# Hybrid transformer block: attention, mLSTM, output projection and mixture of experts

A Trainium2 kernel in Tile, and a series of changes to it. Each change is traced through the code, then its result is given.

The kernel projects a scaled input with float32r matmuls whose operands are split into high and low parts, and interleaves attention work from `Filler` queues. The output projection runs as two loops of eight blocks, `tg` by `nb`. The first takes `mix_d` tiles 0 to 7, adds `x` and stores partial sums to `pa_d`, while `mlstm` is stepped in between; the second takes tiles 8 to 15 and adds `pa_d`. Four `acc` banks of `psA` hold a block's sums, `psB` serves the tags `s` and `t`, and GpSimd scales each weight tile by the gate row `g1b`. Tiles of one tag share a fixed number of slots, and the framework derives all waits from the order of reads and writes in the code.

## The inputs

The reference program's inputs, by name, type and shape:

~~~text
x: float32 [1, 1024, 2048]
c: float32 [1, 2048]
w_ada: float32 [1, 2048, 12288]
b_ada: float32 [1, 12288]
w_in: float32 [1, 2048, 4624]
b_gates: float32 [1, 4, 4]
q_gain: float32 [1, 128]
k_gain: float32 [1, 128]
sink: float32 [1, 8]
m_gain: float32 [1, 1024]
w_out: float32 [1, 2048, 2048]
w_router: float32 [1, 2048, 16]
w_gate: float32 [1, 16, 2048, 1024]
w_up: float32 [1, 16, 2048, 1024]
w_down: float32 [1, 16, 1024, 2048]
~~~

## The kernel

This version passes the check below. Parts that the changes do not touch are left out, as marked.

~~~python
import math
from contextlib import ExitStack, nullcontext
import numpy as np
import concourse.bass as bass
import concourse.tile as tile
from concourse import mybir
from concourse._compat import with_exitstack
F32 = mybir.dt.float32
F32R = mybir.dt.float32r
BF = mybir.dt.bfloat16
I32 = mybir.dt.int32
AF = mybir.ActivationFunctionType
OP = mybir.AluOpType
AX = mybir.AxisListType
PSUM = bass.MemoryType.PSUM
D = 2048
S = 1024
DH = 128
KT = D // 128
NT = S // 128
IN_W = 4624
AQ, AK, AV, MQ, MK, MV, MO, MG = 0, 1024, 1280, 1536, 2048, 2560, 3584, 4608
EPS = 1e-6
QSCALE = DH ** -0.5
BIG = 1e30
RING = 14
RB = 1
XTB = 2
XTL = 1
XRB = 4
LATE = 3
GROUPS = ((0, 4), (4, 6), (6, 8))
XL = 2
XB = ["acc", "acc", "t", "acc"]
PACE, PACEQ = 1.75, 0.5
YB = 5
NLO = 3
def _dram(nc, name, shape, dt=F32):
    return nc.dram_tensor(name, shape, dt, kind="Internal").ap()
def view(ap, offset, dims):
    return bass.AP(tensor=ap.tensor, offset=ap.offset + offset, ap=dims)
class Filler:
    def __init__(self):
        self.queue = []
    def add(self, gen):
        self.queue.append(gen)
    def step(self, n=1):
        while n and self.queue:
            try:
                next(self.queue[0])
                n -= 1
            except StopIteration:
                self.queue.pop(0)
    def drain(self):
        while self.queue:
            self.step()
@with_exitstack
def tile_kernel(ctx: ExitStack, tc: tile.TileContext, x, c, w_ada, b_ada, w_in, b_gates, q_gain, k_gain, sink,
                m_gain, w_out, w_router, w_gate, w_up, w_down, cosT, sinT, ident_in, near, after, out):
    nc = tc.nc
    x = x.rearrange("b s d -> (b s) d")
    out = out.rearrange("b s d -> (b s) d")
    w_ada, w_in, w_out, w_router = (t.rearrange("l a b -> (l a) b") for t in (w_ada, w_in, w_out, w_router))
    w_gate, w_up, w_down = (t.rearrange("l e a b -> (l e) a b") for t in (w_gate, w_up, w_down))
    qT_d = _dram(nc, "qT_d", (8, 128, S))
    kT_d = _dram(nc, "kT_d", (2, 128, S))
# ... lines 67 to 70 left out
    smo_d = _dram(nc, "smo_d", (8, 128, S))
    mix_d = _dram(nc, "mix_d", (16, 128, S))
    gate_d = _dram(nc, "gate_d", (16, S))
    mod_d = _dram(nc, "mod_d", (4, D))
# ... lines 75 to 78 left out
    al_d = _dram(nc, "al_d", (64, 1))
    pa_d = _dram(nc, "pa_d", (S, D))
    x1p_d = _dram(nc, "x1p_d", (S, D))
    consts = ctx.enter_context(tc.tile_pool(name="consts", bufs=1))
    mc_cm = tc.tile_pool(name="mixconsts", bufs=1)
    mc = mc_cm.__enter__()
    wp_cm = tc.tile_pool(name="wp", bufs=3)
    wp = wp_cm.__enter__()
    psA = ctx.enter_context(tc.tile_pool(name="psA", bufs=4, space=PSUM))
    psB = ctx.enter_context(tc.tile_pool(name="psB", bufs=2, space=PSUM))
    def rsqrt(dst, src, tmp):
        nc.scalar.activation(tmp, src, AF.Ln)
        nc.scalar.activation(dst, tmp, AF.Exp, scale=-0.5)
        nc.vector.tensor_mul(tmp, dst, dst)
        nc.vector.tensor_mul(tmp, tmp, src)
        nc.vector.tensor_scalar(tmp, tmp, -0.5, 1.5, op0=OP.mult, op1=OP.add)
        nc.vector.tensor_mul(dst, dst, tmp)
    def bank(tag="s", pool=None, dt=F32):
        pool = pool or (psA if tag == "acc" else psB)
        return pool.tile([128, 512], dt, name=tag, tag=tag)
    ident = consts.tile([128, 128], F32, name="ident")
    nc.scalar.dma_start(ident, ident_in)
    ones = consts.tile([128, 128], F32, name="ones")
    nc.vector.memset(ones, 1.0)
    cols = mc.tile([128, 108], F32, name="cols")
    b_col = cols[:, 0:96]
    sc1p = [mc.tile([128, 4], F32, name=f"sc1p{u}") for u in range(4)]
    sh1 = mc.tile([128, 16], F32, name="sh1")
    csil = mc.tile([128, 16], F32, name="csil")
    qg = mc.tile([128, 2], F32, name="qg")
    kg = mc.tile([128, 2], F32, name="kg")
    mean = mc.tile([128, 2], F32, name="mean")
    nc.vector.memset(mean, 0.0)
    for i in range(2):
        nc.vector.memset(mean[64 * i:64 * i + 64, i:i + 1], 1.0 / DH)
    gb = mc.tile([128, 1], F32, name="gb")
    nc.vector.memset(gb, 0.0)
    maskA = mc.tile([128, 384], F32, name="maskA")
    sinkb = mc.tile([128, 8], F32, name="sinkb")
    craw = mc.tile([128, 16], F32, name="craw")
    nc.gpsimd.dma_start(craw, view(c, 0, [[16, 128], [1, 16]]))
    ce = mc.tile([128, 16], F32, name="ce")
# ... lines 121 to 124 left out
    rows = mc.tile([108, 128], F32, name="rows")
    nc.gpsimd.dma_start(rows[0:96], view(b_ada, 0, [[128, 96], [1, 128]]))
    for i, t in enumerate((q_gain, k_gain)):
        nc.gpsimd.dma_start(rows[96 + 2 * i:98 + 2 * i].rearrange("x (h d) -> x h d", h=2),
                          view(t, 0, [[64, 2], [0, 2], [1, 64]]))
    nc.gpsimd.dma_start(rows[100:108], view(m_gain, 0, [[128, 8], [1, 128]]))
    pt = bank("t")
    nc.tensor.transpose(pt[:, 0:108], rows, ident[0:108, 0:108])
    nc.vector.tensor_copy(cols, pt[:, 0:108])
    nc.vector.tensor_scalar(qg, cols[:, 96:98], QSCALE, None, op0=OP.mult)
    nc.vector.tensor_copy(kg, cols[:, 98:100])
    ada_fill, att_fill = Filler(), Filler()
    nc.scalar.preload_act_table_set("natural_log_exp_and_others")
    hp = tc.tile_pool(name="hp", bufs=1)
    hpool = hp.__enter__()
    hh4 = [hpool.tile([128, 4, S], F32R, name=f"hh{i}") for i in range(4)]
    hl4 = [hpool.tile([128, 4, S], F32R, name=f"hl{i}") for i in range(4)]
    hh, hl = ([t[i // 2][:, 2 * (i % 2):2 * (i % 2) + 2] for i in range(8)] for t in (hh4, hl4))
    def ada_unit(pool, u, rows_at_once, eng, alu):
        acc = pool.tile([128, 512], F32, name="ada_acc", bufs=2 if pool is ae else 1)
        for j0 in range(0, 16, rows_at_once):
            t = pool.tile([128, rows_at_once, 512], F32, name="ada_w")
            eng.dma_start(t, view(w_ada, j0 * 6 * D + u * 512,
                                  [[16 * 6 * D, 128], [6 * D, rows_at_once], [1, 512]]))
            for j in range(rows_at_once):
                k = j0 + j
                if k == 0:
                    alu.tensor_scalar(acc, t[:, j], csil[:, 0:1], None, op0=OP.mult)
                else:
                    alu.scalar_tensor_tensor(acc, t[:, j], csil[:, k:k + 1], acc, op0=OP.mult, op1=OP.add)
            yield None
        yield acc
    def ada_col(pool, u, dst, bcol, plus, rows_at_once, eng, ps=None, alu=nc.vector):
        acc = None
        for acc in ada_unit(pool, u, rows_at_once, eng, alu):
            if acc is None:
                yield
        ps = bank("t") if ps is None else ps
        for b in range(4):
            nc.tensor.matmul(ps[:, b:b + 1], acc[:, b * 128:(b + 1) * 128], ones[:, 0:1], start=True, stop=True)
        nc.vector.scalar_tensor_tensor(dst, ps[:, 0:4], plus, bcol, op0=OP.add, op1=OP.add)
        yield
    def ada_row(pool, u, rows_at_once, eng):
        col = pool.tile([128, 4], F32, name="ada_c", bufs=2)
        yield from ada_col(pool, u, col, b_col[:, 4 * u:4 * u + 4], 0.0, rows_at_once, eng)
        ps = bank("t")
        nc.tensor.transpose(ps[0:4, 0:128], col, ident)
        row = pool.tile([4, 128], F32, name="ada_r", bufs=2)
        nc.vector.tensor_copy(row, ps[0:4, 0:128])
        eng.dma_start(view(mod_d, (u - 8) * 512, [[128, 4], [1, 128]]), row)
        yield
    ae_cm = tc.tile_pool(name="adae", bufs=3, side="right")
    ae = ae_cm.__enter__()
    ps_scale = bank("s")
    with tc.tile_pool(name="xp", bufs=1, side="right") as xp:
        epsc = xp.tile([128, 1], F32, name="epsc")
        nc.vector.memset(epsc, EPS)
        def x_scale(i):
            xt = xp.tile([128, D], F32, name="xt", tag="xt", bufs=4)
            nc.sync.dma_start(xt, x[i * 128:(i + 1) * 128, :])
            dg = xp.tile([128, 128], F32, name="dg", tag="dg", bufs=3)
            ss = xp.tile([128, 5], F32, name="ss", tag="ss", bufs=4)
            for q in range(2):
                sq = wp.tile([128, 1024], BF, name="ev", tag="ev", bufs=2)
# ... lines 189 to 211 left out
    ap_cm = tc.tile_pool(name="adap", bufs=2)
    ap = ap_cm.__enter__()
    bp_cm = tc.tile_pool(name="bias", bufs=1)
    bp = bp_cm.__enter__()
    gcol = mc.tile([128, 3, 64], F32, name="gcol")
    alb = mc.tile([128, 64], F32, name="alb")
    def gate_prep(pool):
        F, B = slice(0, 32), slice(32, 64)
        def t64(name, n=128, bufs=1):
            return pool.tile([64, n], F32, name=name, tag=name, bufs=bufs)
# ... lines 222 to 232 left out
        def scan(cur, op):
            s = 1
            while s < 128:
                nxt = t64("gs", bufs=2)
                nc.vector.tensor_tensor(nxt[F, s:], cur[F, s:], cur[F, :128 - s], op)
                nc.vector.tensor_copy(nxt[F, :s], cur[F, :s])
                nc.vector.tensor_tensor(nxt[B, :128 - s], cur[B, :128 - s], cur[B, s:], op)
                nc.vector.tensor_copy(nxt[B, 128 - s:], cur[B, 128 - s:])
                cur, s = nxt, 2 * s
            return cur
# ... lines 243 to 248 left out
        M = scan(a, OP.max)
# ... lines 250 to 292 left out
    def paired(t, x, put):
        return t.rearrange("p (x h d) -> p x h d" if put else "p (h x d) -> p x h d", x=2, h=2)[:, x]
    def split(raw, kt, width, scale, perm=False):
        n = raw.shape[1]
        hi = wp.tile([128, n, width], F32R, name="w_hi", tag="w_hi")
        lo = wp.tile([128, n, width], F32R, name="w_lo", tag="w_lo")
# ... lines 299 to 302 left out
        for j in range(n):
            k = kt + j
            s = scale[k // 4][:, k % 4:k % 4 + 1]
            r, h, l = raw[:, j, :width], hi[:, j], lo[:, j]
            parts = [(r, h, l)]
            if perm:
                parts = [(paired(r, x, False), paired(h, x, True), paired(l, x, True)) for x in range(2)]
            for r, h, l in parts:
                nc.scalar.mul(h, r, s)
                nc.vector.scalar_tensor_tensor(l, r, s, h, op0=OP.mult, op1=OP.subtract)
        return hi, lo
    def bias_step(accv, raw, kt):
        for j in range(raw.shape[1]):
            s = sh1[:, kt + j:kt + j + 1]
            if kt + j == 0:
                nc.vector.tensor_scalar(accv, raw[:, j], s, None, op0=OP.mult)
            else:
                nc.vector.scalar_tensor_tensor(accv, raw[:, j], s, accv, op0=OP.mult, op1=OP.add)
    def load_w(pool, col0, width, kt, n, name, bufs=None):
        raw = pool.tile([128, n, width], F32, name=name, tag=name, bufs=bufs)
        nc.sync.dma_start(raw, view(w_in, kt * 128 * IN_W + col0, [[IN_W, 128], [128 * IN_W, n], [1, width]]))
        return raw
    def bias_cols(accv, nsub, perm=False):
        if perm:
            acc0, accv = accv, bp.tile([128, 256], F32, name="accq", tag="accq", bufs=1)
            for x in range(2):
                nc.scalar.copy(paired(accv, x, True), paired(acc0, x, False))
        ps = bank("t")
        for sub in range(nsub):
            nc.tensor.matmul(ps[:, sub:sub + 1], accv[:, sub * 128:(sub + 1) * 128], ones[:, 0:1],
                             start=True, stop=True)
        col = bp.tile([128, 2], F32, name="bcol", tag="bcol", bufs=4)
        nc.scalar.copy(col[:, 0:nsub], ps[:, 0:nsub])
        return col
    def mm3(ps, ah, al, bh, bl, start, stop):
        nc.tensor.matmul(ps, ah, bh, start=start, stop=False)
        nc.tensor.matmul(ps, ah, bl, start=False, stop=False)
        return nc.tensor.matmul(ps, al, bh, start=False, stop=stop)
    def accv_tile(width):
        t = bp.tile([128, 512], F32, name="accv", tag="accv", bufs=2)
        return t[:, 0:width]
    def block_T(col0, evac, shifted=True, before=None, pace=PACE, perm=False):
        nsub = 2
        accs = [[bank("acc") for _ in range(2)] for _ in range(nsub)]
        accv = accv_tile(nsub * 128) if shifted else None
        col = None
        for kk in range(8):
            kt = 2 * kk
# ... lines 351 to 353 left out
            if shifted:
                bias_step(accv, raw, kt)
                if kk == 7:
                    col = bias_cols(accv, nsub, perm)
            hi, lo = split(raw, kt, nsub * 128, sc1p, perm)
            for sub in range(nsub):
                for half in range(2):
                    for j in range(2):
                        cs = slice(sub * 128, (sub + 1) * 128)
                        ts = slice(half * 512, (half + 1) * 512)
                        mm3(accs[sub][half], hi[:, j, cs], lo[:, j, cs], hh[kk][:, j, ts], hl[kk][:, j, ts],
                            kt + j == 0, kt + j == KT - 1)
# ... lines 366 to 370 left out
    def ev_tile():
        return wp.tile([128, 512], F32, name="ev", tag="ev", bufs=2)
    def block_N(col0, dst):
        accv = accv_tile(512)
        brow = bp.tile([128, 512], F32, name="brow", tag="brow", bufs=1)
# ... lines 376 to 398 left out
    def keep(base):
        def evac(sub, half, ps, col):
            o = ev_tile()
            nc.scalar.copy(o, ps)
            nc.scalar.dma_start(raw_d[base + 2 * sub + half], o)
        return evac
    def scale_unit(kk):
        if kk % 2 == 0:
            u = kk // 2
            for _ in ada_col(ae, 4 + u, sc1p[u], b_col[:, 16 + 4 * u:20 + 4 * u], 1.0, 2, nc.sync, ps_scale[:, 4 * u:4 * u + 4]):
                pass
# ... lines 410 to 413 left out
    with tc.tile_pool(name="early", bufs=1, side="right") as ep:
        graw = ep.tile([128, KT, 16], F32, name="graw")
        nc.scalar.dma_start(graw, view(w_in, MG, [[IN_W, 128], [128 * IN_W, KT], [1, 16]]))
        zero = ep.tile([128, 128], F32, name="zero")
        nc.gpsimd.memset(zero, 0.0)
        gw = ep.tile([128, KT, 128], F32R, name="gw")
# ... lines 420 to 438 left out
    def with_shift(col0, width, base, evac, perm=False):
        nsub = max(width // 128, 1)
        accv = accv_tile(width)
        for kk in range(8):
            t = ap.tile([128, 2, 512], F32, name="ada_w")
# ... lines 444 to 448 left out
        if width < 128:
            acc16, accv = accv, bp.tile([128, 128], F32, name="accp", tag="accp", bufs=1)
# ... lines 451 to 468 left out
    def head_evac(gain, base):
        ys, y2s = {}, {}
        def evac(sub, half, ps, col):
            rp = rope["pool"]
            y = ys[sub, half] = rp.tile([128, 512], F32, name="y", tag="y", bufs=YB)
# ... lines 474 to 488 left out
            r = rp.tile([128, 3, 16], F32, name="r", tag="r", bufs=2)
            nc.vector.tensor_scalar(r[:, 0], pss[:, 0:16], EPS, None, op0=OP.add)
            rsqrt(r[:, 1], r[:, 0], r[:, 2])
            for half in range(2):
                ts = slice(half * 512, (half + 1) * 512)
                rb = rp.tile([128, 8, 64], F32, name="rb", tag="rb", bufs=RB)
# ... lines 495 to 502 left out
                for x in range(2):
                    a = rp.tile([128, 512], F32, name="a", tag="a", bufs=2)
                    b = rp.tile([128, 512], F32, name="b", tag="b", bufs=2)
# ... lines 506 to 510 left out
        return evac
    def gate_evac(sub, half, ps, col):
        nc.scalar.activation(ps, ps, AF.Identity, bias=col)
        for q in range(4):
            nc.sync.dma_start(gate_d[4 * q:4 * q + 4, half * 512:(half + 1) * 512], ps[32 * q:32 * q + 4])
    def v_evac(sub, half, ps, col):
        rp = rope["pool"]
        nc.scalar.activation(ps, ps, AF.Identity, bias=col)
        pv = bank("s")
        for b in range(4):
            nc.tensor.transpose(pv[:, b * 128:(b + 1) * 128], ps[:, b * 128:(b + 1) * 128], ident)
        o = rp.tile([128, 512], F32, name="a", tag="a", bufs=2)
        nc.vector.tensor_copy(o, pv)
        nc.sync.dma_start(v_d[sub, :, half * 4:half * 4 + 4, :], o)
    for u in range(8, 24):
        ada_fill.add(ada_row(ap, u, 2, nc.sync))
    with tc.tile_pool(name="rope", bufs=1, side="right") as rp:
# ... lines 528 to 531 left out
        cosS = rp.tile([128, S], F32, name="cosS")
        nc.scalar.dma_start(cosS, cosT)
        sinS = rp.tile([128, S], F32, name="sinS")
# ... lines 535 to 543 left out
    at_cm = tc.tile_pool(name="att", bufs=2, side="right")
    at = at_cm.__enter__()
    def attention():
        for g in range(2):
            kT = at.tile([128, S], F32, name="kT", tag="kT", bufs=1)
            nc.sync.dma_start(kT, kT_d[g])
            vS = at.tile([128, NT, DH], F32, name="vS", tag="vS", bufs=1)
            nc.sync.dma_start(vS, v_d[g])
            for n in range(NT):
# ... lines 553 to 555 left out
                q = at.tile([128, 4, 128], F32, name="q", tag="q")
                nc.sync.dma_start(q, view(qT_d, 4 * g * 128 * S + n * 128, [[S, 128], [128 * S, 4], [1, 128]]))
                yield
                st = at.tile([128, 5, 4], F32, name="st", tag="st")
                P = []
                for h in range(4):
                    ps = bank("s")
                    nc.tensor.matmul(ps[:, 0:nk], q[:, h], kT[:, lo * 128:hi * 128], start=True, stop=True)
                    p = at.tile([128, 384], F32, name="P", tag="P", bufs=4)
# ... lines 565 to 581 left out
                PT = []
                for b in range(hi - lo):
# ... lines 584 to 586 left out
                    t = at.tile([128, 512], F32, name="PT", tag="PT", bufs=3)
# ... lines 588 to 596 left out
                o = at.tile([128, 4, 128], F32, name="ao", tag="ao", bufs=1)
# ... lines 598 to 600 left out
    for b in range(2):
        def mk_evac(sub, half, ps, col, b=b):
            o = ev_tile()
            nc.scalar.activation(o, ps, AF.Identity, bias=col)
            nc.scalar.dma_start(mkT_d[2 * b + sub, :, half * 512:(half + 1) * 512], o)
        def mq_evac(sub, half, ps, col, b=b):
            o = ev_tile()
            nc.vector.tensor_scalar(o, ps, col, QSCALE, op0=OP.add, op1=OP.mult)
            nc.scalar.dma_start(mqT_d[2 * b + sub, :, half * 512:(half + 1) * 512], o)
        block_T(MK + 256 * b, mk_evac)
# ... lines 611 to 616 left out
    for b in range(4):
        def mo_evac(sub, half, ps, col, b=b):
            o = ev_tile()
            last_sigmoid[0] = nc.scalar.activation(o, ps, AF.Sigmoid, bias=col)
            nc.scalar.dma_start(smo_d[2 * b + sub, :, half * 512:(half + 1) * 512], o)
        block_T(MO + 256 * b, mo_evac)
    att_fill.drain()
    ada_fill.drain()
    with tc.issue_after(last_sigmoid[0].ins):
        nc.scalar.preload_act_table_set("natural_log_exp_and_others")
    at_cm.__exit__(None, None, None)
    bp_cm.__exit__(None, None, None)
    ap_cm.__exit__(None, None, None)
    hp.__exit__(None, None, None)
    mx_cm = tc.tile_pool(name="mx", bufs=1)
    mx = mx_cm.__enter__()
    g1b = mx.tile([128, D], F32, name="g1b")
    def mix_tile(k):
        raw = mx.tile([128, S], F32, name="mxr", tag="mxr", bufs=2)
        nc.sync.dma_start(raw, mix_d[k])
        h = mx.tile([128, S], F32R, name=f"mxh{k % 8}", tag=f"mxh{k % 8}")
        l = mx.tile([128, S], F32R, name=f"mxl{k % 8}", tag=f"mxl{k % 8}")
        nc.scalar.copy(h, raw)
        nc.vector.tensor_sub(l, raw, h)
        return h, l
    raw_load = [None]
    def out_block(tg, nb, mixes, k0):
        if k0 == 0 and tg == 0:
            nc.sync.dma_start(g1b[:, nb * 512:(nb + 1) * 512], view(mod_d, nb * 512, [[0, 128], [1, 512]]))
        accs = [bank("acc") for _ in range(4)]
        for k in range(8):
            raw = wp.tile([128, 1, 512], F32, name="w_raw", tag="w_raw", bufs=4)
            raw_load[0] = nc.sync.dma_start(raw[:, 0], w_out[(k0 + k) * 128:(k0 + k + 1) * 128,
                                                             nb * 512:(nb + 1) * 512])
            nc.gpsimd.tensor_mul(raw[:, 0], raw[:, 0], g1b[:, nb * 512:(nb + 1) * 512])
            hi, lo = split(raw, k, 512, None)
            if mixes[k] is None:
                mixes[k] = mix_tile(k0 + k)
            h, l = mixes[k]
            for tt in range(4):
                ts = slice((tg * 4 + tt) * 128, (tg * 4 + tt + 1) * 128)
                mm3(accs[tt], h[:, ts], l[:, ts], hi[:, 0], lo[:, 0], k == 0, k == 7)
            yield
        yield accs
    def mlstm(ml):
        msk = ml.tile([128, 2, 128], F32, name="msk", tag="msk", bufs=1)
        nc.sync.dma_start(msk, after)
        for h in range(4):
            qT = ml.tile([128, S], F32, name="mqT", tag="mqT")
            nc.sync.dma_start(qT, mqT_d[h])
            kT = ml.tile([128, S], F32, name="mkT", tag="mkT")
            nc.sync.dma_start(kT, mkT_d[h])
            V = ml.tile([128, NT, 257], F32, name="mV", tag="mV")
            nc.sync.dma_start(V[:, :, 0:256], view(mv_d, h * 256, [[1024, 128], [128 * 1024, NT], [1, 256]]))
            nc.gpsimd.memset(V[:, :, 256:257], 1.0)
            E = ml.tile([128, 2, S], F32, name="mE", tag="mE", bufs=2)
            nc.sync.dma_start(E, view(M_d, h * S, [[0, 128], [4 * S, 2], [1, S]]))
            qe = ml.tile([128, 2, S], F32, name="mqe", tag="mqe", bufs=2)
            nc.sync.dma_start(qe, view(e_d, h * S, [[0, 128], [4 * S, 2], [1, S]]))
            smo = ml.tile([128, 2, S], F32, name="msm", tag="msm")
            nc.sync.dma_start(smo, view(smo_d, 2 * h * 128 * S, [[S, 128], [128 * S, 2], [1, S]]))
            ke = ml.tile([128, 2, S], F32, name="mke", tag="mke")
            C = ml.tile([128, 2, NT, 257], F32, name="mC", tag="mC")
            hs = ml.tile([128, NT, 256], F32, name="mh", tag="mh")
            st = ml.tile([128, 8, NT], F32, name="mst", tag="mst", bufs=2)
            yield
            for c in range(NT):
                cs = slice(c * 128, (c + 1) * 128)
                if c % 4 == 0:
                    pk = bank("s")
# ... lines 687 to 721 left out
            for c in range(NT):
                cs = slice(c * 128, (c + 1) * 128)
                pn = []
                for d in range(2):
# ... lines 726 to 728 left out
                    if inter:
                        nc.tensor.matmul(p[:, 0:257], qe[:, d, cs], C[:, d, c], start=False, stop=True)
                    pn.append(p)
                    nc.vector.tensor_copy(st[:, d, c:c + 1], p[:, 256:257])
                r = h * 8 + c
# ... lines 734 to 737 left out
                t1 = ml.tile([128, 256], F32, name="mt1", tag="mt1", bufs=2)
# ... lines 739 to 746 left out
            for c in range(0, NT, 2):
# ... lines 748 to 753 left out
                for v in range(2):
                    o = smo[:, v, c * 128:(c + 2) * 128]
                    nc.vector.scalar_tensor_tensor(o, pT[:, v * 256:(v + 1) * 256],
                                                   cols[:, 100 + 2 * h + v:101 + 2 * h + v], o,
                                                   op0=OP.mult, op1=OP.mult)
                yield
            nc.sync.dma_start(view(mix_d, (8 + 2 * h) * 128 * S, [[S, 128], [128 * S, 2], [1, S]]), smo)
            yield
    mixes = [None] * 8
    with tc.tile_pool(name="ml", bufs=1, side="right") as ml:
        m_fill = Filler()
        m_fill.add(mlstm(ml))
        for tg in range(2):
            for nb in range(4):
                accs = None
                for k, accs in enumerate(out_block(tg, nb, mixes, 0)):
                    if accs is None and (tg + nb or k > 1):
                        m_fill.step(5)
                for tt in range(4):
                    o = ev_tile()
                    r = (tg * 4 + tt) * 128
                    nc.sync.dma_start(o, x[r:r + 128, nb * 512:(nb + 1) * 512])
                    nc.vector.tensor_add(o, accs[tt], o)
                    nc.scalar.dma_start(pa_d[r:r + 128, nb * 512:(nb + 1) * 512], o)
        m_fill.drain()
    rt = ctx.enter_context(tc.tile_pool(name="route", bufs=1, side="right"))
    ew = ctx.enter_context(tc.tile_pool(name="ew", bufs=8, side="right"))
    chunks = []
    def load_chunk(pool, tag, eng):
        i, half = divmod(len(chunks), 2)
        e, i = divmod(i, 12)
        if i < 8:
            src, off, ld = (w_gate, w_up)[i // 4], e * D * 1024 + (i % 4) * 512 * 1024, 1024
        else:
            src, off, ld = w_down, e * 1024 * D + (i % 2) * 512 * D + ((i - 8) // 2) * 1024, D
        raw = pool.tile([128, 2, 1024], F32, name=tag, tag=tag)
        eng.dma_start(raw, view(src, off + 2 * half * ld, [[4 * ld, 128], [ld, 2], [1, 1024]]))
        chunks.append(raw)
    def load_next(eng=nc.sync):
        if len(chunks) < 16 * 24:
            load_chunk(*((ew, "ew") if len(chunks) % RING < 8 else (ew2, "ew2")), eng)
    o3_cm = tc.tile_pool(name="o3", bufs=2, side="right")
    o3 = o3_cm.__enter__()
    wr = o3.tile([128, 512], F32, name="xr", bufs=XRB)[:, 0:256].rearrange("p (k e) -> p k e", e=16)
    nc.sync.dma_start(wr, view(w_router, 0, [[16, 128], [128 * 16, KT], [1, 16]]))
    rows2 = o3.tile([128, 512], F32, name="xr", bufs=XRB)[0:32, 0:128]
    nc.sync.dma_start(rows2, view(mod_d, D, [[128, 32], [1, 128]]))
    pt = bank("t")
    nc.tensor.transpose(pt[:, 0:32], rows2, ident[0:32, 0:32])
    mcols = o3.tile([128, 32], F32, name="mcols", bufs=1)
    nc.vector.tensor_copy(mcols, pt[:, 0:32])
    pr = o3.tile([128, 512], F32, name="xr", bufs=XRB)[:, 0:256].rearrange("p (k e) -> p k e", e=16)
    nc.vector.tensor_mul(pr, wr, mcols[:, 0:16, None].to_broadcast([128, KT, 16]))
    prs = o3.tile([128, 16], F32, name="prs", bufs=1)
    nc.vector.tensor_reduce(prs, pr.rearrange("p k e -> p e k"), axis=AX.X, op=OP.add)
    pt = bank("t")
    nc.tensor.matmul(pt[:, 0:16], ones, prs, start=True, stop=True)
    lbias = o3.tile([128, 16], F32, name="lbias", bufs=1)
    nc.vector.tensor_copy(lbias, pt[:, 0:16])
    nc.vector.tensor_scalar(mcols[:, 16:32], mcols[:, 16:32], 1.0, None, op0=OP.add)
    nc.vector.tensor_mul(wr, wr, mcols[:, 16:32, None].to_broadcast([128, KT, 16]))
    wr2 = o3.tile([128, KT, 32], F32R, name="wr2", bufs=1)
    nc.scalar.copy(wr2[:, :, 0:16], wr)
    nc.vector.tensor_sub(wr2[:, :, 16:32], wr, wr2[:, :, 0:16])
    fold = o3.tile([32, 16], F32, name="fold", bufs=1)
    nc.vector.tensor_add(fold, ident[0:32, 0:16], ident[0:32, 16:32])
    lgT = o3.tile([32, 4, 128], F32, name="lgT", bufs=1)
    sh2x = rt.tile([128, 16], F32, name="sh2x")
    sc2x = rt.tile([128, 16], F32, name="sc2x")
# ... lines 823 to 825 left out
    g2b = rt.tile([128, D], F32, name="g2b")
    nc.sync.dma_start(g2b, view(mod_d, 3 * D, [[0, 128], [1, D]]))
    ssq = o3.tile([128, NT, 4], F32, name="ssq", bufs=1)
    rs = rt.tile([128, 4, NT], F32, name="rs")
    aff = rt.tile([128, NT, 16], F32, name="aff")
    place = rt.tile([128, NT, 2], BF, name="place")
    info = rt.tile([128, NT, 16, 6], BF, name="info")
    rem = o3.tile([128, 4, 16], F32, name="rem", bufs=1)
    rrem = o3.tile([128, 4], F32, name="rrem", bufs=1)
    rpart = o3.tile([128, 4, 3], BF, name="rpart", bufs=1)
    iot = rt.tile([128, 128], F32, name="iot")
    nc.gpsimd.iota(iot, pattern=[[1, 128]], base=0, channel_multiplier=0, allow_small_or_imprecise_dtypes=True)
    pcol = o3.tile([128, 1], F32, name="pcol", bufs=1)
# ... lines 839 to 842 left out
    before = rt.tile([128, 128], BF, name="before")
# ... lines 844 to 848 left out
    def affinities(g):
# ... lines 850 to 854 left out
        L = aff[:, gs]
# ... lines 856 to 880 left out
    def spread(e, t0, t1):
        ps = bank("s")
        for i in range(t0, t1):
            nc.tensor.transpose(ps[:, (i - t0) * 128:(i - t0 + 1) * 128], aff[:, i, e:e + 1].to_broadcast([128, 128]),
                                ident)
        return ps
    def count(cnt, e, i, row, own, t0, t1, c):
        a = aff[:, i, e:e + 1]
        def add(part, op, c):
            hits = rt.tile([128, 512], BF, name="hits", bufs=2)
            nc.vector.tensor_scalar(hits[:, part], row[:, part], a, 0.0, op0=op, op1=OP.add,
                                    accum_out=cnt[:, i, c:c + 1])
# ... lines 893 to 899 left out
        hits = rt.tile([128, 512], BF, name="hits", bufs=2)
        nc.vector.scalar_tensor_tensor(hits[:, 0:128], row[:, k:k + 128], a, before, op0=OP.is_equal, op1=OP.mult,
                                       accum_out=cnt[:, i, 2:3])
    def rank(cnt, e, groups, g):
        t0, t1 = groups[g]
        for h in range(g + 1):
            row = spread(e, *groups[h])
            for i in range(0 if h == g else t0, t1):
                own = groups[h][0] <= i < groups[h][1]
                count(cnt, e, i, row, own, *groups[h], 3 + (h if i >= groups[h][1] else h - 1))
                yield
    cnt = [rt.tile([128, NT, 5 - e], F32, name=f"cnt{e}") for e in range(2)]
# ... lines 912 to 914 left out
    def run(gen):
        for _ in gen:
            pass
    best = rt.tile([16, 128], F32, name="best")
    pace = {"n": 0}
    def largest(buf, paced=False):
        for i in range(16):
            with tc.issue_after(pace["lo"].ins) if paced else nullcontext():
                nc.vector.max(best[:, 8 * i:8 * i + 8], buf)
                if i < 15:
                    nc.vector.match_replace(buf, best[:, 8 * i:8 * i + 8], buf, -1.0)
            yield
    def by_expert(g):
        ps = bank("s")
        for i in range(4):
            nc.tensor.transpose(ps[0:16, i * 128:(i + 1) * 128], aff[:, 4 * g + i], ident)
        return ps
    def presort():
        buf = o3.tile([16, 512], F32, name="affT", bufs=1)
        nc.scalar.copy(buf, by_expert(0)[0:16])
        yield
        yield from largest(buf)
    def residual(t, nb, xr):
        ps = bank("s")
        for b in range(4):
            nc.tensor.transpose(ps[:, b * 128:(b + 1) * 128], xr[:, b * 128:(b + 1) * 128], ident)
        xh = o3.tile([128, 512], F32R, name="xTh", bufs=XTB)
        xl = o3.tile([128, 512], F32R, name="xTl", bufs=XTL)
        nc.scalar.copy(xh, ps)
        nc.vector.tensor_sub(xl, ps, xh)
        sq = rt.tile([128, 512], BF, name="hits", bufs=2)
        nc.scalar.activation(sq, xr, AF.Square, accum_out=ssq[:, t, nb:nb + 1])
        yield
        pl = bank("t")
        for b in range(4):
            for i, xp in enumerate((xh, xl)):
                nc.tensor.matmul(pl[0:32, 0:128], wr2[:, nb * 4 + b], xp[:, b * 128:(b + 1) * 128],
                                 start=b + i == 0, stop=b + i == 4)
        if nb == 0:
            nc.vector.tensor_copy(lgT[:, t % 4], pl[0:32, 0:128])
        else:
            nc.vector.tensor_add(lgT[:, t % 4], lgT[:, t % 4], pl[0:32, 0:128])
        yield
    for tg in range(2):
        for nb in range(4):
            ns = slice(nb * 512, (nb + 1) * 512)
            pre = []
            accs = None
            for k, accs in enumerate(out_block(tg, nb, mixes, 8)):
                r_fill.step(2)
                if len(chunks) < 8 and nb and k % 2:
                    with tc.issue_after(raw_load[0].ins):
                        load_next()
                if 4 <= k < 8:
                    r = (tg * 4 + k - 4) * 128
                    xr = o3.tile([128, 512], F32, name="xr", bufs=XRB)
                    nc.sync.dma_start(xr, pa_d[r:r + 128, ns])
                    pre.append(xr)
            last = nb == 3 and tg == 1
            if last:
                r_fill.drain()
            for tt in range(4):
                nc.vector.tensor_add(pre[tt], accs[tt], pre[tt])
            res = [residual(tg * 4 + tt, nb, pre[tt]) for tt in range(4)]
            if last:
                for i in (0, 1, 0, 1, 2, 3):
# ... lines 981 to 988 left out
                parts(2)
            for tt in range(4):
                r = slice((tg * 4 + tt) * 128, (tg * 4 + tt + 1) * 128)
                nc.sync.dma_start(out[r, ns], pre[tt])
                xq = ev_tile()
                src = pre[tt].rearrange("t (p j) -> t p j", j=4)
                (nc.gpsimd.tensor_copy if last else nc.scalar.copy)(xq.rearrange("t (j p) -> t p j", j=4), src)
                stored = nc.sync.dma_start(x1p_d[r, ns], xq)
                if not last:
                    r_fill.add(res[tt])
            if tg == 1 and nb == 0:
                for e in range(2):
                    run(rank(cnt[e], e, halves, 0))
                r_fill.add(presort())
            if nb == 3 and tg == 0:
                r_fill.drain()
                affinities(0)
                parts(0)
    o3_cm.__exit__(None, None, None)
    mx_cm.__exit__(None, None, None)
    wp_cm.__exit__(None, None, None)
    mc_cm.__exit__(None, None, None)
    tp = ctx.enter_context(tc.tile_pool(name="top", bufs=1, side="right"))
    tri = tp.tile([128, 128], BF, name="tri")
    nc.gpsimd.memset(tri, 1.0)
    nc.gpsimd.affine_select(tri, tri, pattern=[[1, 128]], compare_op=OP.is_ge, fill=0.0, base=0, channel_multiplier=-1)
    onb = tp.tile([128, 128], BF, name="onb")
    nc.gpsimd.memset(onb, 1.0)
    slot = tp.tile([128, NT, 16], F32, name="slot")
    ew2 = ctx.enter_context(tc.tile_pool(name="ew2", bufs=RING - 8))
# ... lines 1019 to 1021 left out
    mo_p = ctx.enter_context(tc.tile_pool(name="moe", bufs=1))
    todo = [0]
    def select(tp):
        buf = tp.tile([16, 640], F32, name="affT")
        with tc.issue_after(P[0]["at"].ins):
            nc.vector.tensor_copy(buf[:, 512:640], best)
        nc.scalar.copy(buf[:, 0:512], by_expert(1)[0:16])
        yield
        yield from largest(buf, True)
        pt = bank("t")
        nc.tensor.transpose(pt[:, 0:16], best[:, 127:128].to_broadcast([16, 128]), ident[0:16, 0:16])
        thr = tp.tile([128, 16], F32, name="thr")
        nc.vector.tensor_copy(thr, pt[:, 0:16])
        tb = thr[:, None, :].to_broadcast([128, NT, 16])
        ge = tp.tile([128, NT + 1, 2, 16], BF, name="ge")
# ... lines 1037 to 1039 left out
        gx = tp.tile([128, NT + 1, 2, 16], BF, name="gx")
# ... lines 1041 to 1050 left out
        rk = tp.tile([128, NT + 1, 2, 16], F32, name="rk")
        nc.vector.tensor_scalar(rk, ppv, -1000.0, None, op0=OP.add)
        cg = tp.tile([128, 16], F32, name="cg")
# ... lines 1054 to 1059 left out
    def prep(e, p):
        oh = mo_p.tile([128, NT, 128], BF, name="oh")
# ... lines 1062 to 1066 left out
        mt = mo_p.tile([128, 12], F32, name="mt", bufs=3)
        nc.vector.tensor_copy(mt[:, 0:2], pm[:, 0:2])
        idx = mo_p.tile([128, 1], I32, name="idx", bufs=3)
        p["at"] = nc.vector.scalar_tensor_tensor(idx, mt[:, 0:1], 128.0, mt[:, 1:2], op0=OP.mult, op1=OP.add)
        xg = mo_p.tile([128, D], F32, name="xg")
# ... lines 1072 to 1082 left out
    def tokens_T(p, after=None):
        p["xh"], p["xl"] = [], []
        for q in range(4):
            xh = mo_p.tile([128, 4, 128], F32R, name=f"xh{q}")
            xl = mo_p.tile([128, 4, 128], F32R, name=f"xl{q}")
            ps = bank("t")
            tmp = mo_p.tile([128, 512], F32, name="xtmp", bufs=2)
# ... lines 1090 to 1104 left out
    def chunk():
        for half in range(2):
            raw = chunks[todo[0]]
            todo[0] += 1
            for j in range(2):
                hi = mo_p.tile([128, 1024], F32R, name="ehi", bufs=4)
                lo = mo_p.tile([128, 1024], F32R, name="elo", bufs=NLO)
# ... lines 1112 to 1119 left out
    def gate_up(p, side):
        accs = []
        yt = mo_p.tile([128, D], F32, name="y")
# ... lines 1123 to 1142 left out
    def hidden_T(p):
        p["hh"], p["hl"] = [], []
        for q in range(2):
# ... lines 1146 to 1148 left out
            hh = mo_p.tile([128, 4, 128], F32R, name="hTh", bufs=2)
            hl = mo_p.tile([128, 4, 128], F32R, name="hTl", bufs=2)
# ... lines 1151 to 1173 left out
    def second():
        with tc.issue_after(P[0]["at"].ins):
            yield from rank(cnt[1], 1, halves, 1)
        nc.vector.tensor_reduce(slot[:, :, 1], cnt[1], axis=AX.X, op=OP.add)
    P = [{} for _ in range(16)]
# ... lines 1179 to 1207 left out
_INS = ["x", "c", "w_ada", "b_ada", "w_in", "b_gates", "q_gain", "k_gain", "sink", "m_gain", "w_out", "w_router",
# ... lines 1209 to 1223 left out
def bind(nc, inputs):
    arrays, args = {}, []
    given = [(n, np.ascontiguousarray(inputs[n])) for n in _INS] + list(_constants().items())
    for name, a in given:
        a = np.ascontiguousarray(a)
        arrays[f"in_{name}_dram"] = a
        args.append(nc.dram_tensor(f"in_{name}_dram", a.shape, mybir.dt.from_np(a.dtype), kind="ExternalInput").ap())
    args.append(nc.dram_tensor("out_0_dram", (1, S, D), F32, kind="ExternalOutput").ap())
    return arrays, args
def kernel(**inputs):
    import concourse.bacc as _bacc
    from concourse.bass_utils import run_bass_kernel_spmd as _run
    nc = _bacc.Bacc("TRN2", target_bir_lowering=False, num_devices=1)
    arrays, args = bind(nc, inputs)
    with tile.TileContext(nc, schedule_with_timeline_sim=True) as tc:
        tile_kernel(tc, *args)
    r = _run(nc, [arrays], core_ids=[0])
    return r.results[0]["out_0_dram"]
~~~

## The check

Each version is built for the chip and then run in the instruction-level simulator with its race detector on. The run must end, and the outputs must be finite and agree with the reference within bounds. A version can fail by a data race (a PSUM bank conflict among them), a semaphore race, a deadlock, NaN or inf, wrong values, a read of memory that it has not written, or a refusal by the build. The simulator fills memory that was never written with NaN and refuses most reads of bytes that still belong to an earlier tile. Tile gives a tile its slot at its first write; tiles of one tag take their slots in the order in which the code first writes them, while other ready work may be reordered; a deadlock over slots is found when the kernel is built.

## Change 1, to the kernel above

~~~diff
--- before.py
+++ after.py
@@ -763,12 +763,14 @@
     with tc.tile_pool(name="ml", bufs=1, side="right") as ml:
         m_fill = Filler()
         m_fill.add(mlstm(ml))
-        for tg in range(2):
-            for nb in range(4):
+        for tg, nb in [(1, 0), (1, 1), (1, 2), (1, 3), (0, 1), (0, 2), (0, 3), (0, 0)]:
                 accs = None
                 for k, accs in enumerate(out_block(tg, nb, mixes, 0)):
-                    if accs is None and (tg + nb or k > 1):
+                    if accs is None and (tg == 0 or nb or k > 1):
                         m_fill.step(5)
+                if tg + nb == 0:
+                    held = accs
+                    break
                 for tt in range(4):
                     o = ev_tile()
                     r = (tg * 4 + tt) * 128
~~~

The first output-projection loop now visits the `tg = 1` blocks first and the `(0, 0)` block last, where it keeps `accs` as `held` and breaks before the store to `pa_d`. Two things are to be checked: whether every column range of `g1b` is written before `nc.gpsimd.tensor_mul` reads it, and whether every part of `pa_d` that the second loop loads into `xr` has been written.

`out_block` loads `g1b[:, nb * 512:(nb + 1) * 512]` only under `if k0 == 0 and tg == 0`, which the diff leaves alone. The first block is now (1, 0). With `tg` = 1 it issues no load, yet at k = 0 its `nc.gpsimd.tensor_mul` reads columns 0 to 511 of `g1b`. Their load belongs to block (0, 0), the eighth visited; blocks (1, 1) to (1, 3) also read ahead of their loads.

The pool `mx` opens after `hp.__exit__(None, None, None)`, on the same side and directly above `wp`, where `hp` stood. So `g1b`, the first tile of `mx`, lies over `hh0`, the first of `hp`. The multiply reads bytes that still belong to `hh0`, which the simulator refuses.

`pa_d` holds a second fault. The break skips the store of rows 0 to 511, columns 0 to 511, which the second loop loads into `xr`. That load comes a whole loop later, so the read of `g1b` is met first.

Verdict: it reads memory that it has not written, or goes out of bounds.

Result: the version read memory that it had not written, or went out of bounds.

~~~text
RuntimeError: Attempt to read data for sbuf tensor g1b_8865 (id: 1274) accessed memory that's potentially conflicting with
  - hh0_112 (line 140, id: 24)
~~~

## Change 2, to the kernel above

~~~diff
--- before.py
+++ after.py
@@ -56,7 +56,8 @@
             self.step()
 @with_exitstack
 def tile_kernel(ctx: ExitStack, tc: tile.TileContext, x, c, w_ada, b_ada, w_in, b_gates, q_gain, k_gain, sink,
-                m_gain, w_out, w_router, w_gate, w_up, w_down, cosT, sinT, ident_in, near, after, out):
+                m_gain, w_out, w_router, w_gate, w_up, w_down, cosT, sinT, ident_in, near, after, out,
+                upto=99):
     nc = tc.nc
     x = x.rearrange("b s d -> (b s) d")
     out = out.rearrange("b s d -> (b s) d")
@@ -113,7 +114,7 @@
         nc.vector.memset(mean[64 * i:64 * i + 64, i:i + 1], 1.0 / DH)
     gb = mc.tile([128, 1], F32, name="gb")
     nc.vector.memset(gb, 0.0)
-    maskA = mc.tile([128, 384], F32, name="maskA")
+    maskA = mc.tile([128, 384], F32, name="maskA", tag="maskA")
     sinkb = mc.tile([128, 8], F32, name="sinkb")
     craw = mc.tile([128, 16], F32, name="craw")
     nc.gpsimd.dma_start(craw, view(c, 0, [[16, 128], [1, 16]]))
@@ -135,10 +136,17 @@
     nc.vector.tensor_copy(kg, cols[:, 98:100])
     ada_fill, att_fill = Filler(), Filler()
     nc.scalar.preload_act_table_set("natural_log_exp_and_others")
+    mx_cm = tc.tile_pool(name="mx", bufs=1)
+    mx = mx_cm.__enter__()
     hp = tc.tile_pool(name="hp", bufs=1)
     hpool = hp.__enter__()
-    hh4 = [hpool.tile([128, 4, S], F32R, name=f"hh{i}") for i in range(4)]
-    hl4 = [hpool.tile([128, 4, S], F32R, name=f"hl{i}") for i in range(4)]
+    def quad(slot, dt=F32R):
+        pool = mx if slot < 5 else hpool
+        return pool.tile([128, 4, S], dt, name=f"quad{slot}", tag=f"quad{slot}")
+    hh4, hl4 = [], []
+    for i in range(4):
+        hh4.append(quad(2 * i))
+        hl4.append(quad(2 * i + 1))
     hh, hl = ([t[i // 2][:, 2 * (i % 2):2 * (i % 2) + 2] for i in range(8)] for t in (hh4, hl4))
     def ada_unit(pool, u, rows_at_once, eng, alu):
         acc = pool.tile([128, 512], F32, name="ada_acc", bufs=2 if pool is ae else 1)
@@ -331,7 +339,7 @@
         for sub in range(nsub):
             nc.tensor.matmul(ps[:, sub:sub + 1], accv[:, sub * 128:(sub + 1) * 128], ones[:, 0:1],
                              start=True, stop=True)
-        col = bp.tile([128, 2], F32, name="bcol", tag="bcol", bufs=4)
+        col = mc.tile([128, 2], F32, name="bcol", tag="bcol", bufs=4)
         nc.scalar.copy(col[:, 0:nsub], ps[:, 0:nsub])
         return col
     def mm3(ps, ah, al, bh, bl, start, stop):
@@ -628,22 +636,29 @@
     bp_cm.__exit__(None, None, None)
     ap_cm.__exit__(None, None, None)
     hp.__exit__(None, None, None)
-    mx_cm = tc.tile_pool(name="mx", bufs=1)
-    mx = mx_cm.__enter__()
-    g1b = mx.tile([128, D], F32, name="g1b")
-    def mix_tile(k):
-        raw = mx.tile([128, S], F32, name="mxr", tag="mxr", bufs=2)
-        nc.sync.dma_start(raw, mix_d[k])
-        h = mx.tile([128, S], F32R, name=f"mxh{k % 8}", tag=f"mxh{k % 8}")
-        l = mx.tile([128, S], F32R, name=f"mxl{k % 8}", tag=f"mxl{k % 8}")
-        nc.scalar.copy(h, raw)
-        nc.vector.tensor_sub(l, raw, h)
+    if upto <= 1:
+        wp_cm.__exit__(None, None, None)
+        return
+    work = quad(0, F32)
+    g1b = work[:, 0:2].rearrange("p a b -> p (a b)")
+    mxh4, mxl4 = zip(*[(quad(a), quad(b)) for a, b in ((1, 3), (2, 4))])
+    def mix_tile(k, raw=None):
+        whole = raw is None
+        if whole:
+            raw = work[:, 2 + k % 2]
+            nc.sync.dma_start(raw, mix_d[k])
+        h, l = (t[k % 8 // 4][:, k % 4] for t in (mxh4, mxl4))
+        n = S if whole else 512
+        for ts in [slice(i, i + n) for i in range(0, S, n)]:
+            nc.scalar.copy(h[:, ts], raw[:, ts])
+            nc.vector.tensor_sub(l[:, ts], raw[:, ts], h[:, ts])
         return h, l
     raw_load = [None]
-    def out_block(tg, nb, mixes, k0):
-        if k0 == 0 and tg == 0:
+    def out_block(tg, nb, mixes, k0, accs=None, tts=range(4)):
+        if k0 == 0 and tg == 1:
             nc.sync.dma_start(g1b[:, nb * 512:(nb + 1) * 512], view(mod_d, nb * 512, [[0, 128], [1, 512]]))
-        accs = [bank("acc") for _ in range(4)]
+        begin = accs is None
+        accs = accs or [bank("acc") for _ in tts]
         for k in range(8):
             raw = wp.tile([128, 1, 512], F32, name="w_raw", tag="w_raw", bufs=4)
             raw_load[0] = nc.sync.dma_start(raw[:, 0], w_out[(k0 + k) * 128:(k0 + k + 1) * 128,
@@ -653,9 +668,9 @@
             if mixes[k] is None:
                 mixes[k] = mix_tile(k0 + k)
             h, l = mixes[k]
-            for tt in range(4):
+            for acc, tt in zip(accs, tts):
                 ts = slice((tg * 4 + tt) * 128, (tg * 4 + tt + 1) * 128)
-                mm3(accs[tt], h[:, ts], l[:, ts], hi[:, 0], lo[:, 0], k == 0, k == 7)
+                mm3(acc, h[:, ts], l[:, ts], hi[:, 0], lo[:, 0], begin and k == 0, k == 7 and k0 + tg + nb > 0)
             yield
         yield accs
     def mlstm(ml):
@@ -757,18 +772,23 @@
                                                    cols[:, 100 + 2 * h + v:101 + 2 * h + v], o,
                                                    op0=OP.mult, op1=OP.mult)
                 yield
-            nc.sync.dma_start(view(mix_d, (8 + 2 * h) * 128 * S, [[S, 128], [128 * S, 2], [1, S]]), smo)
+            if h < 3:
+                nc.sync.dma_start(view(mix_d, (8 + 2 * h) * 128 * S, [[S, 128], [128 * S, 2], [1, S]]), smo)
+            else:
+                last_head.append(smo)
             yield
-    mixes = [None] * 8
+    mixes, last_head = [None] * 8, []
     with tc.tile_pool(name="ml", bufs=1, side="right") as ml:
         m_fill = Filler()
         m_fill.add(mlstm(ml))
-        for tg in range(2):
-            for nb in range(4):
+        for tg, nb in [(1, 0), (1, 1), (1, 2), (1, 3), (0, 1), (0, 2), (0, 3), (0, 0)]:
                 accs = None
                 for k, accs in enumerate(out_block(tg, nb, mixes, 0)):
-                    if accs is None and (tg + nb or k > 1):
+                    if accs is None and (tg == 0 or nb or k > 1):
                         m_fill.step(5)
+                if tg + nb == 0:
+                    held = accs
+                    break
                 for tt in range(4):
                     o = ev_tile()
                     r = (tg * 4 + tt) * 128
~~~

The change builds the mix tiles and `g1b` from `quad` slots shared with `hh4` and `hl4`, moves `bcol` to `mc`, reorders the first projection loop, and keeps `held` and the last head's `smo` on chip. Two things are to be checked: whether each `quad` slot is rewritten only after its earlier tile's last read, and whether all of `mix_d` and `pa_d` that the second loop loads has been written.

In `mx` the tags `quad0` to `quad4` have one slot each of 4 * 1024 * 4 = 16384 bytes per partition, first held by `hh4[0]`, `hl4[0]`, `hh4[1]`, `hl4[1]` and `hh4[2]`. `work` and the four mix tiles request the same tags later, so each first write waits until every access to the earlier tile is done. This place holds.

Block (0, 0) sets `held = accs` and breaks ahead of the store to `pa_d`. The `tg` = 1 blocks store rows 512 to 1023, and (0, 1) to (0, 3) store columns from 512 on. The second loop is unchanged: at k = 4 of its first block, `nc.sync.dma_start(xr, pa_d[r:r + 128, ns])` loads rows 0 to 127, columns 0 to 511, all never written, so NaN.

A second fault is that `smo` of h = 3 goes to `last_head`, leaving `mix_d[14]` and `mix_d[15]` unwritten. `mix_tile` asks for 14 only at k = 6, into `work[:, 2]`, which tile 12 must first give up. The `pa_d` load is met first.

Verdict: it produces NaN or inf.

Result: the version produced NaN or inf.

~~~text
NonfiniteError: pa_d has 65536 nan elements, 100%
~~~

## Change 3, to the kernel above

~~~diff
--- before.py
+++ after.py
@@ -56,7 +56,8 @@
             self.step()
 @with_exitstack
 def tile_kernel(ctx: ExitStack, tc: tile.TileContext, x, c, w_ada, b_ada, w_in, b_gates, q_gain, k_gain, sink,
-                m_gain, w_out, w_router, w_gate, w_up, w_down, cosT, sinT, ident_in, near, after, out):
+                m_gain, w_out, w_router, w_gate, w_up, w_down, cosT, sinT, ident_in, near, after, out,
+                upto=99):
     nc = tc.nc
     x = x.rearrange("b s d -> (b s) d")
     out = out.rearrange("b s d -> (b s) d")
@@ -628,6 +629,9 @@
     bp_cm.__exit__(None, None, None)
     ap_cm.__exit__(None, None, None)
     hp.__exit__(None, None, None)
+    if upto <= 1:
+        wp_cm.__exit__(None, None, None)
+        return
     mx_cm = tc.tile_pool(name="mx", bufs=1)
     mx = mx_cm.__enter__()
     g1b = mx.tile([128, D], F32, name="g1b")
@@ -640,10 +644,11 @@
         nc.vector.tensor_sub(l, raw, h)
         return h, l
     raw_load = [None]
-    def out_block(tg, nb, mixes, k0):
-        if k0 == 0 and tg == 0:
+    def out_block(tg, nb, mixes, k0, accs=None):
+        if k0 == 0 and tg == 1:
             nc.sync.dma_start(g1b[:, nb * 512:(nb + 1) * 512], view(mod_d, nb * 512, [[0, 128], [1, 512]]))
-        accs = [bank("acc") for _ in range(4)]
+        begin = accs is None
+        accs = accs or [bank("acc") for _ in range(4)]
         for k in range(8):
             raw = wp.tile([128, 1, 512], F32, name="w_raw", tag="w_raw", bufs=4)
             raw_load[0] = nc.sync.dma_start(raw[:, 0], w_out[(k0 + k) * 128:(k0 + k + 1) * 128,
@@ -655,7 +660,7 @@
             h, l = mixes[k]
             for tt in range(4):
                 ts = slice((tg * 4 + tt) * 128, (tg * 4 + tt + 1) * 128)
-                mm3(accs[tt], h[:, ts], l[:, ts], hi[:, 0], lo[:, 0], k == 0, k == 7)
+                mm3(accs[tt], h[:, ts], l[:, ts], hi[:, 0], lo[:, 0], begin and k == 0, k == 7 and k0 + tg + nb > 0)
             yield
         yield accs
     def mlstm(ml):
@@ -763,12 +768,14 @@
     with tc.tile_pool(name="ml", bufs=1, side="right") as ml:
         m_fill = Filler()
         m_fill.add(mlstm(ml))
-        for tg in range(2):
-            for nb in range(4):
+        for tg, nb in [(1, 0), (1, 1), (1, 2), (1, 3), (0, 1), (0, 2), (0, 3), (0, 0)]:
                 accs = None
                 for k, accs in enumerate(out_block(tg, nb, mixes, 0)):
-                    if accs is None and (tg + nb or k > 1):
+                    if accs is None and (tg == 0 or nb or k > 1):
                         m_fill.step(5)
+                if tg + nb == 0:
+                    held = accs
+                    break
                 for tt in range(4):
                     o = ev_tile()
                     r = (tg * 4 + tt) * 128
@@ -776,6 +783,10 @@
                     nc.vector.tensor_add(o, accs[tt], o)
                     nc.scalar.dma_start(pa_d[r:r + 128, nb * 512:(nb + 1) * 512], o)
         m_fill.drain()
+    if upto <= 2:
+        mx_cm.__exit__(None, None, None)
+        wp_cm.__exit__(None, None, None)
+        return
     rt = ctx.enter_context(tc.tile_pool(name="route", bufs=1, side="right"))
     ew = ctx.enter_context(tc.tile_pool(name="ew", bufs=8, side="right"))
     chunks = []
@@ -960,7 +971,8 @@
             ns = slice(nb * 512, (nb + 1) * 512)
             pre = []
             accs = None
-            for k, accs in enumerate(out_block(tg, nb, mixes, 8)):
+            first_block = tg + nb == 0
+            for k, accs in enumerate(out_block(tg, nb, mixes, 8, held if first_block else None)):
                 r_fill.step(2)
                 if len(chunks) < 8 and nb and k % 2:
                     with tc.issue_after(raw_load[0].ins):
@@ -968,7 +980,7 @@
                 if 4 <= k < 8:
                     r = (tg * 4 + k - 4) * 128
                     xr = o3.tile([128, 512], F32, name="xr", bufs=XRB)
-                    nc.sync.dma_start(xr, pa_d[r:r + 128, ns])
+                    nc.sync.dma_start(xr, (x if first_block else pa_d)[r:r + 128, ns])
                     pre.append(xr)
             last = nb == 3 and tg == 1
             if last:
@@ -1008,6 +1020,8 @@
     mx_cm.__exit__(None, None, None)
     wp_cm.__exit__(None, None, None)
     mc_cm.__exit__(None, None, None)
+    if upto <= 3:
+        return
     tp = ctx.enter_context(tc.tile_pool(name="top", bufs=1, side="right"))
     tri = tp.tile([128, 128], BF, name="tri")
     nc.gpsimd.memset(tri, 1.0)
~~~

The first projection loop runs its `(0, 0)` block last and hands the unfinished sums as `held` to the second loop, which adds `x` there instead of `pa_d`; early returns on `upto` are added. Two things are to be checked: whether the four `acc` banks of `held` keep their sums until the second loop continues them, and whether each column range of `g1b` is loaded before its first use.

The pool `psA` has `bufs=4`, and the four [128, 512] F32 tiles of block (0, 0) take all four banks. Each bank gets 8 * 3 = 24 matmuls in the first loop and, through `held`, 24 more in the second. Only the first of these 48 starts a sum, since `begin` is false when `accs` is passed in. The slots stay taken until `nc.vector.tensor_add(pre[tt], accs[tt], pre[tt])` has read them. The setup and functions printed between the loops, and the printed lines of `mlstm`, ask for `bank("t")` and `bank("s")`, which come from `psB`; by the Trainium skill's PSUM page, a starting matmul clears written-bits only in its own bank. The sums survive, and `(x if first_block else pa_d)[r:r + 128, ns]` takes `x` for exactly the block whose store was skipped.

The load of `g1b` now stands under `if k0 == 0 and tg == 1`. Blocks (1, 0) to (1, 3) come first, and each loads its 512 columns ahead of its own `nc.gpsimd.tensor_mul`. The `tg` = 0 blocks read ranges already loaded. `upto` stays 99, so no early return is taken.

Verdict: it passes the check.

Result: the version passed the check.
